# A change to a kernel

A Trainium2 kernel in Tile. Each change is traced through the code before it is run; then its result is given, and at the end why.

## The inputs

From the reference program:

~~~python
D_MODEL = 1024
BATCH = 1
SEQ = 512
DEPTH = 2
EPS = 1e-6
D_FF = 2816
Q_BLOCK = 128
NUM_BUCKETS = 32
MAX_DISTANCE = 1024
ROPE_THETA = 10000.0
NEG_BIG = -1e30
DIFF_HEADS = 4
DIFF_QK_DIM = 32
DIFF_V_DIM = 64
DIL_HEADS = 6
DIL_HEAD_DIM = 64
DIL_PATTERNS = ((128, 1), (512, 4), (2048, 16))
MLA_HEADS = 6
MLA_Q_RANK = 256
MLA_KV_RANK = 128
MLA_NOPE_DIM = 64
MLA_ROPE_DIM = 32
MLA_V_DIM = 64
DIFF_WIDTH = DIFF_HEADS * DIFF_V_DIM
DIL_WIDTH = DIL_HEADS * DIL_HEAD_DIM
MLA_WIDTH = MLA_HEADS * MLA_V_DIM
MIX_WIDTH = DIFF_WIDTH + DIL_WIDTH + MLA_WIDTH
BIAS_HEADS = DIFF_HEADS + DIL_HEADS
IN_SIZES = (DIFF_HEADS * 2 * DIFF_QK_DIM, DIFF_HEADS * 2 * DIFF_QK_DIM, DIFF_WIDTH,
            DIL_WIDTH, DIL_WIDTH, DIL_WIDTH,
            MLA_Q_RANK, MLA_KV_RANK + MLA_ROPE_DIM)
IN_WIDTH = sum(IN_SIZES)
kernel_name = 'hybrid_parallel_diff_dilated_mla_encoder'
_drawn_inputs = setup_inputs
def setup_inputs(seed: int = 0) -> dict:
    key = jax.random.key(seed)
    keys = iter(jax.random.split(key, 32))
    L = DEPTH
    def w(shape, fan_in):
        return jax.random.normal(next(keys), shape, jnp.float32) * fan_in ** -0.5
    def g(shape):
        return 1.0 + 0.05 * jax.random.normal(next(keys), shape, jnp.float32)
    return {
        'x': jax.random.normal(next(keys), (BATCH, SEQ, D_MODEL), jnp.float32),
        'rel_bias': 0.5 * jax.random.normal(next(keys), (NUM_BUCKETS, BIAS_HEADS), jnp.float32),
        'ffn1_norm': g((L, D_MODEL)),
        'ffn1_wg': w((L, D_MODEL, D_FF), D_MODEL),
        'ffn1_wu': w((L, D_MODEL, D_FF), D_MODEL),
        'ffn1_wd': w((L, D_FF, D_MODEL), D_FF),
        'mix_norm': g((L, D_MODEL)),
        'w_in': w((L, D_MODEL, IN_WIDTH), D_MODEL),
        'diff_q_norm': g((L, DIFF_QK_DIM)),
        'diff_k_norm': g((L, DIFF_QK_DIM)),
        'diff_lambda': 0.1 * jax.random.normal(next(keys), (L, 4, DIFF_QK_DIM), jnp.float32),
        'diff_subln': g((L, DIFF_V_DIM)),
        'dil_q_norm': g((L, DIL_HEAD_DIM)),
        'dil_k_norm': g((L, DIL_HEAD_DIM)),
        'mla_q_norm': g((L, MLA_Q_RANK)),
        'mla_q_up': w((L, MLA_Q_RANK, MLA_HEADS * (MLA_NOPE_DIM + MLA_ROPE_DIM)), MLA_Q_RANK),
        'mla_kv_norm': g((L, MLA_KV_RANK)),
        'mla_kv_up': w((L, MLA_KV_RANK, MLA_HEADS * (MLA_NOPE_DIM + MLA_V_DIM)), MLA_KV_RANK),
        'mla_qn': g((L, MLA_NOPE_DIM + MLA_ROPE_DIM)),
        'mla_kn': g((L, MLA_NOPE_DIM + MLA_ROPE_DIM)),
        'w_o': w((L, MIX_WIDTH, D_MODEL), MIX_WIDTH),
        'ffn2_norm': g((L, D_MODEL)),
        'ffn2_wg': w((L, D_MODEL, D_FF), D_MODEL),
        'ffn2_wu': w((L, D_MODEL, D_FF), D_MODEL),
        'ffn2_wd': w((L, D_FF, D_MODEL), D_FF),
    }
def setup_inputs(seed=0):
    import zlib
    import numpy as np
    out = dict(_drawn_inputs(seed))
    spreads = {}
    factors = {'diff_q_norm': 2.886,
     'dil_q_norm': 8.0,
     'dil_k_norm': 8.0,
     'mla_q_norm': 8.0,
     'mla_kv_norm': 7.051,
     'mla_qn': 8.0,
     'mla_kn': 8.0}
    for name, (base, spread) in spreads.items():
        noise = np.random.default_rng([zlib.crc32(name.encode()), seed]).standard_normal(out[name].shape)
        drawn = base * np.exp(spread * noise) if base else spread * noise
        out[name] = __import__('jax').numpy.asarray(drawn.astype(out[name].dtype))
    for name, factor in factors.items():
        out[name] = (out[name] * factor).astype(out[name].dtype)
    return out
~~~

## The kernel

This version passes the check below.

~~~python
import math
from contextlib import ExitStack
import numpy as np
import concourse.bass as bass
import concourse.tile as tile
from concourse import mybir
from concourse.masks import make_identity
from concourse._compat import with_exitstack
F32 = mybir.dt.float32
F32R = mybir.dt.float32r
AF = mybir.ActivationFunctionType
ALU = mybir.AluOpType
AX = mybir.AxisListType
PSUM = bass.MemoryType.PSUM
DRAM = bass.MemoryType.DRAM
P = 128
D = 1024
S = 512
L = 2
FF = 2816
KD = D // P
NT = S // P
EPS = 1e-6
BIG = 3.0e38
DIFF_H, DIL_H, MLA_H = 4, 6, 6
HEADS = DIFF_H + DIL_H
C_DQ, C_DV, C_LQ, C_LV, C_MQ = 0, 512, 768, 1536, 1920
LAG_T, LAG_AV, PREP = 2, 3, 1
FF_GROUPS = (4, 4, 4, 4, 4, 2)
@with_exitstack
def encoder_kernel(ctx: ExitStack, tc, T: dict, out):
    nc = tc.nc
    cp = ctx.enter_context(tc.tile_pool(name="cp", bufs=1))
    sb = ctx.enter_context(tc.tile_pool(name="sb", bufs=1))
    ps = ctx.enter_context(tc.tile_pool(name="ps", bufs=2, space=PSUM))
    dr = ctx.enter_context(tc.tile_pool(name="dr", bufs=1, space=DRAM))
    uid = [0]
    def nm(s):
        uid[0] += 1
        return f"{s}_{uid[0]}"
    def bank(tag):
        return ps.tile([P, 512], F32, tag=tag, bufs=PS_BUFS[tag], name=nm("ps" + tag))
    def t2k(tag, bufs, dt=F32, shape=(P, 512)):
        return sb.tile(list(shape), dt, tag=tag, bufs=bufs, name=nm(tag))
    def small(tag, shape, bufs=3):
        return sb.tile(list(shape), F32, tag=tag, bufs=bufs, name=nm(tag))
    PS_BUFS = {"A": 2, "B": 2, "C": 1, "D": 2, "E": 1}
    N_XG, N_A, N_PT, N_RAW, N_W, N_QK = 16, 6, 2, 2, 4, 8
    def split(hi, lo, src, scale=None):
        if scale is None:
            nc.scalar.activation(hi, src, AF.Copy)
            nc.vector.tensor_tensor(out=lo, in0=src, in1=hi.bitcast(F32), op=ALU.subtract)
        else:
            nc.scalar.activation(hi, src, AF.Copy, scale=scale)
            nc.vector.scalar_tensor_tensor(
                out=lo, in0=src, scalar=scale, in1=hi.bitcast(F32), op0=ALU.mult, op1=ALU.subtract
            )
    def mm3(o, a, b):
        n = len(a)
        for i in range(n):
            (ah, al), (bh, bl) = a[i], b[i]
            nc.tensor.matmul(o, ah, bh, start=(i == 0), stop=False)
            nc.tensor.matmul(o, ah, bl, start=False, stop=False)
            nc.tensor.matmul(o, al, bh, start=False, stop=(i == n - 1))
    ident = cp.tile([P, P], F32, name="ident")
    make_identity(nc, ident)
    ones = cp.tile([P, P], F32, name="ones")
    nc.vector.memset(ones, 1.0)
    nhalf = cp.tile([P, 64], F32, name="nhalf")
    nc.gpsimd.memset(nhalf, -0.5)
    def rstd(dst, ssq, n, cols):
        nc.vector.tensor_scalar(dst, ssq, 1.0 / n, EPS, op0=ALU.mult, op1=ALU.add)
        nc.gpsimd.tensor_tensor(out=dst, in0=dst, in1=nhalf[:, :cols], op=ALU.pow)
    xtok = []
    for t in range(NT):
        xt_ = sb.tile([P, D], F32, tag="whi", bufs=N_W, name=nm("xtok"))
        nc.sync.dma_start(xt_, T["x"][0, t * P:(t + 1) * P, :])
        xtok.append(xt_)
    grow = sb.tile([P, P], F32, tag="zn", bufs=3, name="grow")
    nc.vector.memset(grow, 1.0)
    G_COL = {}
    r0 = 0
    for name in ("ffn1_norm", "mix_norm", "ffn2_norm", "mla_q_norm", "mla_kv_norm"):
        n = T[name].shape[1] // P
        nc.scalar.dma_start(grow[r0:r0 + L * n, :], T[name].rearrange("l (k p) -> (l k) p", p=P))
        G_COL[name] = (r0, n)
        r0 += L * n
    for name, rep, w in (("diff_q_norm", 3, 32), ("diff_k_norm", 3, 32), ("dil_q_norm", 2, 64),
                         ("dil_k_norm", 2, 64), ("mla_qn", 1, 64), ("mla_kn", 1, 64)):
        for j in range(rep):
            nc.scalar.dma_start(grow[r0:r0 + L, j * w:(j + 1) * w], T[name][:, 0:w])
        G_COL[name] = (r0, 1)
        r0 += L
    gT = cp.tile([P, P], F32, name="gT")
    pg = bank("D")
    nc.tensor.transpose(pg[:, :P], grow, ident)
    nc.vector.tensor_copy(gT, pg[:, :P])
    def gcol(name, l, k=0):
        a, n = G_COL[name]
        c = a + l * n + k
        return gT[:, c:c + 1]
    for name, sc in (("diff_q_norm", 32 ** -0.5), ("dil_q_norm", 64 ** -0.5), ("mla_qn", 96 ** -0.5)):
        a, _ = G_COL[name]
        nc.vector.tensor_scalar(gT[:, a:a + L], gT[:, a:a + L], sc, None, op0=ALU.mult)
    xT = [cp.tile([P, S], F32, name=f"xT{k}") for k in range(KD)]
    for k in range(KD):
        px = bank("ABCD"[k % 4])
        for t in range(NT):
            nc.tensor.transpose(px[:, t * P:(t + 1) * P], xtok[t][:, k * P:(k + 1) * P], ident)
        nc.vector.tensor_copy(xT[k], px)
    def norm_operand(name, l):
        xg, sq = [], None
        for k in range(KD):
            h = t2k("xg", N_XG, F32R)
            lo = t2k("xg", N_XG, F32R)
            split(h, lo, xT[k], gcol(name, l, k))
            xg.append((h, lo))
            s_ = t2k("qk", N_QK)
            nc.scalar.activation(s_, xT[k], AF.Square)
            if k == 0:
                sq = t2k("o", 3)
                nc.gpsimd.tensor_copy(sq, s_)
            else:
                nc.gpsimd.tensor_tensor(out=sq, in0=sq, in1=s_, op=ALU.add)
        pst = bank("C")
        for t in range(NT):
            nc.tensor.matmul(pst[:, t:t + 1], sq[:, t * P:(t + 1) * P], ones[:, 0:1], start=True, stop=True)
        r = small("r", [P, NT], 2)
        rstd(r, pst[:, 0:NT], D, NT)
        return xg, r
    def row_bcast(r):
        dg = t2k("qk", N_QK)
        for t in range(NT):
            nc.vector.tensor_scalar(dg[:, t * P:(t + 1) * P], ident, r[:, t:t + 1], None, op0=ALU.mult)
        pb = bank("E")
        nc.tensor.matmul(pb, ones, dg, start=True, stop=True)
        rb = t2k("o", 3)
        nc.vector.tensor_copy(rb, pb)
        return rb
    def wload(src, shape):
        raw = sb.tile(list(shape), F32, tag="raw", bufs=N_RAW, name=nm("raw"))
        nc.sync.dma_start(raw, src)
        return raw
    def wsplit(src, shape):
        h = sb.tile(list(shape), F32R, tag="whi", bufs=N_W, name=nm("whi"))
        lo = sb.tile(list(shape), F32R, tag="wlo", bufs=N_W, name=nm("wlo"))
        split(h, lo, src)
        return h, lo
    def ffn(l, pre, last):
        xg, r = norm_operand(pre + "_norm", l)
        rb = row_bcast(r)
        wg = T[pre + "_wg"][l].rearrange("(k p) c -> p k c", p=P)
        wu = T[pre + "_wu"][l].rearrange("(k p) c -> p k c", p=P)
        wd = T[pre + "_wd"][l].rearrange("(j p) c -> p j c", p=P)
        m0 = 0
        for gi, gn in enumerate(FF_GROUPS):
            aT = []
            for m in range(m0, m0 + gn, 2):
                cols = slice(m * P, (m + 2) * P)
                rg = wload(wg[:, :, cols], [P, KD, 2 * P])
                ru = wload(wu[:, :, cols], [P, KD, 2 * P])
                for i in range(2):
                    c = slice(i * P, (i + 1) * P)
                    gh, gl = wsplit(rg[:, :, c], [P, KD, P])
                    pG = bank("A")
                    mm3(pG, [(gh[:, k, :], gl[:, k, :]) for k in range(KD)], xg)
                    uh, ul = wsplit(ru[:, :, c], [P, KD, P])
                    pU = bank("B")
                    mm3(pU, [(uh[:, k, :], ul[:, k, :]) for k in range(KD)], xg)
                    tg = t2k("qk", N_QK)
                    nc.vector.tensor_tensor(out=tg, in0=pG, in1=rb, op=ALU.mult)
                    sg = t2k("qk", N_QK)
                    nc.scalar.activation(sg, tg, AF.Silu)
                    tu = t2k("qk", N_QK)
                    nc.vector.tensor_tensor(out=tu, in0=pU, in1=rb, op=ALU.mult)
                    nc.vector.tensor_tensor(out=tu, in0=tu, in1=sg, op=ALU.mult)
                    ah = t2k("a", N_A, F32R)
                    al = t2k("a", N_A, F32R) if len(aT) < 2 else t2k("pt", N_PT, F32R)
                    split(ah, al, tu)
                    aT.append((ah, al))
            for dp in range(KD // 2):
                rw = wload(wd[:, m0:m0 + gn, 2 * dp * P:2 * (dp + 1) * P], [P, gn, 2 * P])
                for i in range(2):
                    d = 2 * dp + i
                    dh, dl = wsplit(rw[:, :, i * P:(i + 1) * P], [P, gn, P])
                    pY = bank("D")
                    mm3(pY, [(dh[:, j, :], dl[:, j, :]) for j in range(gn)], aT)
                    nc.vector.scalar_tensor_tensor(
                        out=xT[d], in0=pY, scalar=0.5, in1=xT[d], op0=ALU.mult, op1=ALU.add
                    )
                    if last and gi == len(FF_GROUPS) - 1:
                        store_out(d)
            m0 += gn
    def store_out(d):
        po = bank("C")
        for t in range(NT):
            nc.tensor.transpose(po[:, t * P:(t + 1) * P], xT[d][:, t * P:(t + 1) * P], ident)
        o = t2k("qk", N_QK)
        nc.vector.tensor_copy(o, po)
        nc.scalar.dma_start(
            out[0, :, d * P:(d + 1) * P].rearrange("(t p) c -> p t c", p=P),
            o.rearrange("p (t c) -> p t c", t=NT),
        )
    rb33 = cp.tile([33, HEADS], F32, name="rb33")
    nc.vector.memset(rb33, 0.0)
    nc.vector.memset(rb33[32:33, DIFF_H:HEADS], 1.0)
    nc.scalar.dma_start(rb33[0:32, :], T["rel_bias"])
    oh = sb.tile([33, 1024], F32, tag="raw", bufs=N_RAW, name="oh")
    nc.scalar.dma_start(oh, T["c_onehot"])
    vec = sb.tile([HEADS, 1024], F32, tag="wlo", bufs=N_W, name="vec")
    for j in range(2):
        pv = bank("C")
        nc.tensor.matmul(pv[:HEADS, :], rb33, oh[:, j * 512:(j + 1) * 512], start=True, stop=True)
        nc.vector.tensor_copy(vec[:, j * 512:(j + 1) * 512], pv[:HEADS, :])
    dvec = dr.tile([HEADS, 1024], F32, name="dvec")
    nc.scalar.dma_start(dvec, vec)
    drep = [dr.tile([P, 1024], F32, name=f"drep{h}") for h in range(HEADS)]
    for h in range(HEADS):
        nc.scalar.dma_start(drep[h], dvec[h:h + 1, :].to_broadcast([P, 1024]))
    def toeplitz(h):
        b = sb.tile([P, 896], F32, tag="toe", bufs=2, name=nm("toe"))
        nc.scalar.dma_start(b, bass.AP(drep[h].tensor, drep[h].offset + 127, [[1023, P], [1, 896]]))
        return b
    lamb = sb.tile([P, L, 4, 32], F32, tag="zn", bufs=3, name="lamb")
    nc.scalar.dma_start(lamb, T["diff_lambda"][None, :, :, :].to_broadcast([P, L, 4, 32]))
    lpr = sb.tile([P, L, 2, 32], F32, tag="zn", bufs=3, name="lpr")
    nc.vector.tensor_tensor(out=lpr, in0=lamb[:, :, 0::2, :], in1=lamb[:, :, 1::2, :], op=ALU.mult)
    ldot = cp.tile([P, L, 2], F32, name="ldot")
    nc.vector.tensor_reduce(out=ldot, in_=lpr, axis=AX.X, op=ALU.add)
    lexp = cp.tile([P, L, 2], F32, name="lexp")
    nc.scalar.activation(lexp, ldot, AF.Exp)
    nlam = cp.tile([P, L], F32, name="nlam")
    nc.vector.tensor_tensor(out=nlam, in0=lexp[:, :, 1], in1=lexp[:, :, 0], op=ALU.subtract)
    subg = cp.tile([P, L, 64], F32, name="subg")
    nc.scalar.dma_start(subg, T["diff_subln"][None, :, :].to_broadcast([P, L, 64]))
    for l in range(L):
        li = 0.8 - 0.6 * math.exp(-0.3 * (l + 1))
        nc.vector.tensor_scalar(nlam[:, l:l + 1], nlam[:, l:l + 1], -li, None, op0=ALU.add)
        nc.vector.tensor_scalar(subg[:, l, :], subg[:, l, :], 1.0 - li, None, op0=ALU.mult)
    cs = sb.tile([P, NT, 2, 16], F32, tag="zn", bufs=3, name="cs")
    nc.scalar.dma_start(cs, T["c_rope"].rearrange("(t p) a c -> p t a c", p=P))
    ropeC, ropeS = {}, {}
    for nme in ("mla_qn", "mla_kn"):
        gr = sb.tile([P, L, 32], F32, tag="zn", bufs=3, name=nm("gr"))
        nc.scalar.dma_start(gr, T[nme][None, :, 64:96].to_broadcast([P, L, 32]))
        for l in range(L):
            c_ = cp.tile([P, NT, 2, 16], F32, name=nm("rc"))
            s_ = cp.tile([P, NT, 2, 16], F32, name=nm("rs"))
            for a in range(2):
                g_ = gr[:, l, None, a * 16:(a + 1) * 16].to_broadcast([P, NT, 16])
                nc.vector.tensor_tensor(out=c_[:, :, a, :], in0=cs[:, :, 0, :], in1=g_, op=ALU.mult)
                g_ = gr[:, l, None, (1 - a) * 16:(2 - a) * 16].to_broadcast([P, NT, 16])
                nc.vector.tensor_tensor(out=s_[:, :, a, :], in0=cs[:, :, 1, :], in1=g_, op=ALU.mult)
            nc.vector.tensor_scalar(s_[:, :, 0, :], s_[:, :, 0, :], -1.0, None, op0=ALU.mult)
            ropeC[nme, l], ropeS[nme, l] = c_, s_
    def mixer(l):
        xg, r = norm_operand("mix_norm", l)
        win = T["w_in"][l].rearrange("(k p) c -> p k c", p=P)
        def project(c0, n, dst):
            wl_ = []
            def load():
                raw = wload(win[:, :, c0:c0 + n], [P, KD, n])
                for hh in range(2):
                    h, lo = wsplit(raw[:, hh * 4:(hh + 1) * 4, :], [P, 4, n])
                    wl_.extend((h[:, k, :], lo[:, k, :]) for k in range(4))
            def piece(t):
                if t == 0:
                    load()
                pp = bank("A")
                tk = slice(t * P, (t + 1) * P)
                mm3(pp[:, :n], [(a[:, tk], b[:, tk]) for a, b in xg], wl_)
                nc.scalar.activation(dst(t), pp[:, :n], AF.Copy, scale=r[:, t:t + 1])
            return [lambda t=t: piece(t) for t in range(NT)]
        def group_ssq(z, a0, ng, w, rs):
            def piece(t):
                s_ = sb.tile([P, ng, w], F32, tag="zsq", bufs=1, name=nm("zsq"))
                nc.scalar.activation(s_.rearrange("p g d -> p (g d)"), z[:, t, a0 * w:(a0 + ng) * w], AF.Square)
                nc.vector.tensor_reduce(out=rs[:, t, :], in_=s_, axis=AX.X, op=ALU.add)
            return [lambda t=t: piece(t) for t in range(NT)]
        def flat_rstd(rs, w):
            rf = rs.rearrange("p t g -> p (t g)")
            rstd(rf, rf, w, rf.shape[-1])
        def transpose4(zsel, rows, tag="C"):
            pt = bank(tag)
            for t in range(NT):
                nc.tensor.transpose(pt[:rows, t * P:(t + 1) * P], zsel(t), ident)
            return pt
        mixT = []
        def close_pair(o):
            pt = transpose4(lambda t: o[:, t, :], P)
            h = t2k("xg", N_XG, F32R)
            lo = t2k("xg", N_XG, F32R)
            split(h, lo, pt)
            mixT.append((h, lo))
        def norm_heads(z, g, w, rsg, rep):
            zn = sb.tile([P, NT, rep, w], F32, tag="zn", bufs=3, name=nm("zn"))
            for rp in range(rep):
                nc.gpsimd.tensor_tensor(
                    out=zn[:, :, rp, :], in0=z[:, :, g * w:(g + 1) * w],
                    in1=rsg.to_broadcast([P, NT, w]), op=ALU.mult,
                )
            return zn
        class Head:
            bias = None
            maps = 1
            toe = None
        zd = sb.tile([P, NT, 512], F32, tag="zd", bufs=1, name=nm("zd"))
        rsd = [small("rsd", [P, NT, 8], 2) for _ in range(2)]
        for j in range(2):
            for f in project(256 * j, 256, lambda t: zd[:, t, 256 * j:256 * (j + 1)]):
                f()
            for f in group_ssq(zd, 8 * j, 8, 32, rsd[j]):
                f()
            flat_rstd(rsd[j], 32)
        vd = sb.tile([P, NT, 256], F32, tag="v1", bufs=1, name=nm("vd"))
        for f in project(C_DV, 256, lambda t: vd[:, t, :]):
            f()
        o_cur = {}
        def pair_of(key, h):
            if h % 2 == 0:
                o_cur[key] = sb.tile([P, NT, P], F32, tag="o", bufs=3, name=nm("o"))
            return o_cur[key]
        def diff_head(h):
            hd = Head()
            hd.maps = 2
            hd.bias = h
            qk = {}
            def prep(c, j):
                g = 2 * h + c
                gname = ("diff_q_norm", "diff_k_norm")[j]
                zn = norm_heads(zd, j * 8 + g, 32, rsd[j][:, :, g:g + 1], 3)
                pt = transpose4(lambda t: zn[:, t].rearrange("p a b -> p (a b)"), 96)
                qt = t2k("qk", N_QK, F32R)
                gc = gcol(gname, l)
                nc.scalar.activation(qt[:96], pt[:96], AF.Copy, scale=gc[:96])
                b0 = 64 if j == 0 else 32
                sl = slice(b0, b0 + 32)
                nc.vector.scalar_tensor_tensor(
                    out=qt[sl], in0=pt[sl], scalar=gc[sl], in1=qt[sl].bitcast(F32),
                    op0=ALU.mult, op1=ALU.subtract,
                )
                qk[c, j] = qt
            hd.prep = [lambda c=c, j=j: prep(c, j) for c in range(2) for j in range(2)]
            def score(c, t, pS):
                nc.tensor.matmul(pS, qk[c, 0][:96, t * P:(t + 1) * P], qk[c, 1][:96, :], start=True, stop=True)
            hd.score = score
            hd.v = lambda kt: vd[:, kt, h * 64:(h + 1) * 64]
            def done(av, inv):
                o = pair_of("d", h)
                w = small("dw", [P, NT, 64], 1)
                nc.vector.tensor_tensor(out=w, in0=av, in1=inv, op=ALU.mult)
                w2 = small("dw2", [P, NT, 64], 1)
                nc.scalar.activation(w2, w, AF.Square)
                rr = small("drr", [P, NT], 2)
                nc.vector.tensor_reduce(out=rr, in_=w2, axis=AX.X, op=ALU.add)
                rstd(rr, rr, 64, NT)
                nc.vector.tensor_tensor(out=w, in0=w, in1=rr[:, :, None].to_broadcast([P, NT, 64]), op=ALU.mult)
                nc.vector.tensor_tensor(
                    out=o[:, :, (h % 2) * 64:(h % 2) * 64 + 64], in0=w,
                    in1=subg[:, l, None, :].to_broadcast([P, NT, 64]), op=ALU.mult,
                )
                if h % 2 == 1:
                    late.append(lambda: close_pair(o))
            hd.done = done
            return hd
        zl = sb.tile([P, NT, 768], F32, tag="zl", bufs=1, name=nm("zl"))
        vl = sb.tile([P, NT, 384], F32, tag="v2", bufs=1, name=nm("vl"))
        rsl = [small("rsl", [P, NT, 6], 2) for _ in range(2)]
        fill = []
        for j in range(3):
            fill += project(C_LQ + 256 * j, 256, lambda t, j=j: zl[:, t, 256 * j:256 * (j + 1)])
            if j:
                fill += group_ssq(zl, 6 * (j - 1), 6, 64, rsl[j - 1])
                fill.append(lambda j=j: flat_rstd(rsl[j - 1], 64))
        for j in range(2):
            fill += project(C_LV + 192 * j, 192, lambda t, j=j: vl[:, t, 192 * j:192 * (j + 1)])
        def scaled_out(key, h):
            def done(av, inv):
                o = pair_of(key, h)
                nc.vector.tensor_tensor(out=o[:, :, (h % 2) * 64:(h % 2) * 64 + 64], in0=av, in1=inv, op=ALU.mult)
                if h % 2 == 1:
                    late.append(lambda: close_pair(o))
            return done
        def dil_head(h):
            hd = Head()
            hd.bias = DIFF_H + h
            qk = {}
            def prep(j):
                zn = norm_heads(zl, j * 6 + h, 64, rsl[j][:, :, h:h + 1], 2)
                pt = transpose4(lambda t: zn[:, t].rearrange("p a b -> p (a b)"), P, "CA"[j])
                gc = gcol(("dil_q_norm", "dil_k_norm")[j], l)
                hi = t2k("qk", N_QK, F32R)
                if j == 0:
                    nc.scalar.activation(hi, pt, AF.Copy, scale=gc)
                    nc.vector.scalar_tensor_tensor(
                        out=hi[64:], in0=pt[64:], scalar=gc[64:], in1=hi[64:].bitcast(F32),
                        op0=ALU.mult, op1=ALU.subtract,
                    )
                    qk[0] = hi
                else:
                    lo = t2k("qk", N_QK, F32R)
                    split(hi, lo, pt, gc)
                    qk[1], qk[2] = hi, lo
            hd.prep = [lambda j=j: prep(j) for j in range(2)]
            def score(c, t, pS):
                q = qk[0][:, t * P:(t + 1) * P]
                nc.tensor.matmul(pS, q, qk[1], start=True, stop=False)
                nc.tensor.matmul(pS, q, qk[2], start=False, stop=True)
            hd.score = score
            hd.v = lambda kt: vl[:, kt, h * 64:(h + 1) * 64]
            hd.done = scaled_out("l", h)
            return hd
        zm = sb.tile([P, NT, 416], F32, tag="zm", bufs=1, name=nm("zm"))
        for j in range(2):
            fill += project(C_MQ + 208 * j, 208, lambda t, j=j: zm[:, t, 208 * j:208 * (j + 1)])
        st = small("mst", [P, 3, NT], 1)
        rqc = small("rqc", [P, 2, NT], 1)
        lat = []
        def lat_stats():
            for t in range(NT):
                for i, (a, b) in enumerate(((0, 256), (256, 384), (384, 416))):
                    s_ = sb.tile([P, 256], F32, tag="zsq", bufs=1, name=nm("zsq"))
                    nc.scalar.activation(s_[:, :b - a], zm[:, t, a:b], AF.Square, accum_out=st[:, i, t:t + 1])
            for i, n in enumerate((256, 128)):
                nc.vector.tensor_scalar(rqc[:, i, :], st[:, i, :], 1.0 / n, EPS, op0=ALU.mult, op1=ALU.add)
            rqcf = rqc.rearrange("p a t -> p (a t)")
            nc.gpsimd.tensor_tensor(out=rqcf, in0=rqcf, in1=nhalf[:, :2 * NT], op=ALU.pow)
        def lat_operand(j):
            pt = transpose4(lambda t: zm[:, t, j * P:(j + 1) * P], P)
            hi = t2k("xg", N_XG, F32R)
            lo = t2k("xg", N_XG, F32R)
            split(hi, lo, pt, gcol("mla_q_norm", l, j) if j < 2 else gcol("mla_kv_norm", l))
            lat.append((hi, lo))
        fill.append(lat_stats)
        fill += [lambda j=j: lat_operand(j) for j in range(3)]
        zq = sb.tile([P, NT, MLA_H, 96], F32, tag="zq", bufs=1, name=nm("zq"))
        vm = sb.tile([P, NT, 384], F32, tag="v1", bufs=1, name=nm("vm"))
        zk = sb.tile([P, NT, MLA_H, 64], F32, tag="zd", bufs=1, name=nm("zk"))
        rq = [small("rsq", [P, NT, 3], 2) for _ in range(2)]
        rk = small("rsk", [P, NT, MLA_H], 1)
        def q_up():
            raw = wload(T["mla_q_up"][l].rearrange("(k p) c -> p k c", p=P), [P, 2, 576])
            for j in range(2):
                h_, l_ = wsplit(raw[:, :, 288 * j:288 * (j + 1)], [P, 2, 288])
                for t in range(NT):
                    tk = slice(t * P, (t + 1) * P)
                    pp = bank("A")
                    mm3(pp[:, :288], [(lat[k][0][:, tk], lat[k][1][:, tk]) for k in range(2)],
                        [(h_[:, k, :], l_[:, k, :]) for k in range(2)])
                    nc.scalar.activation(
                        zq[:, t, 3 * j:3 * j + 3, :].rearrange("p a b -> p (a b)"), pp[:, :288], AF.Copy,
                        scale=rqc[:, 0, t:t + 1],
                    )
        def kv_up():
            raw = wload(T["mla_kv_up"][l], [P, 768])
            for j in range(2):
                h_, l_ = wsplit(raw[:, 384 * j:384 * (j + 1)], [P, 384])
                for t in range(NT):
                    tk = slice(t * P, (t + 1) * P)
                    pp = bank("A")
                    mm3(pp[:, :384], [(lat[2][0][:, tk], lat[2][1][:, tk])], [(h_, l_)])
                    p3 = pp[:, :384].rearrange("p (h c) -> p h c", h=3)
                    nc.scalar.activation(
                        zk[:, t, 3 * j:3 * j + 3, :], p3[:, :, 0:64], AF.Copy, scale=rqc[:, 1, t:t + 1]
                    )
                    nc.vector.tensor_scalar(
                        vm[:, t, 192 * j:192 * (j + 1)].rearrange("p (h c) -> p h c", h=3), p3[:, :, 64:128],
                        rqc[:, 1, t:t + 1], None, op0=ALU.mult,
                    )
        def k_ssq():
            for t in range(NT):
                s_ = sb.tile([P, MLA_H, 64], F32, tag="zsq", bufs=1, name=nm("zsq"))
                nc.scalar.activation(s_, zk[:, t], AF.Square)
                nc.vector.tensor_reduce(out=rk[:, t, :], in_=s_, axis=AX.X, op=ALU.add)
            nc.vector.tensor_tensor(
                out=rk, in0=rk, in1=st[:, 2, :][:, :, None].to_broadcast([P, NT, MLA_H]), op=ALU.add
            )
            flat_rstd(rk, 96)
        kr = small("kr", [P, NT, 32], 1)
        kr2 = small("kr2", [P, NT, 32], 1)
        def rotary():
            c_, s_ = ropeC["mla_kn", l], ropeS["mla_kn", l]
            for a in range(2):
                nc.vector.tensor_tensor(
                    out=kr2[:, :, 16 * a:16 * a + 16], in0=zm[:, :, 400 - 16 * a:416 - 16 * a], in1=s_[:, :, a, :],
                    op=ALU.mult,
                )
            nc.vector.tensor_tensor(
                out=kr, in0=zm[:, :, 384:416], in1=c_.rearrange("p t a c -> p t (a c)"), op=ALU.mult
            )
            nc.vector.tensor_tensor(out=kr, in0=kr, in1=kr2, op=ALU.add)
            c_, s_ = ropeC["mla_qn", l], ropeS["mla_qn", l]
            rot = sb.tile([P, NT, MLA_H, 32], F32, tag="toe", bufs=2, name=nm("rot"))
            for a in range(2):
                nc.vector.tensor_tensor(
                    out=rot[:, :, :, 16 * a:16 * a + 16], in0=zq[:, :, :, 80 - 16 * a:96 - 16 * a],
                    in1=s_[:, :, None, a, :].to_broadcast([P, NT, MLA_H, 16]), op=ALU.mult,
                )
            for a in range(2):
                qs = zq[:, :, :, 64 + 16 * a:80 + 16 * a]
                nc.vector.tensor_tensor(
                    out=qs, in0=qs, in1=c_[:, :, None, a, :].to_broadcast([P, NT, MLA_H, 16]), op=ALU.mult
                )
            nc.vector.tensor_tensor(out=zq[:, :, :, 64:96], in0=zq[:, :, :, 64:96], in1=rot, op=ALU.add)
        fill += [q_up, kv_up]
        for j in range(2):
            fill += group_ssq(zq.rearrange("p t h c -> p t (h c)"), 3 * j, 3, 96, rq[j])
            fill.append(lambda j=j: flat_rstd(rq[j], 96))
        fill += [k_ssq, rotary]
        def mla_head(h):
            hd = Head()
            qk = {}
            def prep(j):
                zn = sb.tile([P, NT, 96], F32, tag="zn", bufs=3, name=nm("zn"))
                if j == 0:
                    nc.gpsimd.tensor_tensor(
                        out=zn, in0=zq[:, :, h, :], in1=rq[h // 3][:, :, h % 3:h % 3 + 1].to_broadcast([P, NT, 96]),
                        op=ALU.mult,
                    )
                else:
                    nc.gpsimd.tensor_tensor(
                        out=zn[:, :, 0:64], in0=zk[:, :, h, :],
                        in1=rk[:, :, h:h + 1].to_broadcast([P, NT, 64]), op=ALU.mult,
                    )
                    nc.gpsimd.tensor_tensor(
                        out=zn[:, :, 64:96], in0=kr, in1=rk[:, :, h:h + 1].to_broadcast([P, NT, 32]), op=ALU.mult
                    )
                pt = transpose4(lambda t: zn[:, t, :], 96, "CA"[j])
                hi = t2k("qk", N_QK, F32R)
                lo = t2k("qk", N_QK, F32R)
                split(hi[:96], lo[:96], pt[:96], gcol(("mla_qn", "mla_kn")[j], l)[:96])
                qk[j] = (hi, lo)
            hd.prep = [lambda j=j: prep(j) for j in range(2)]
            def score(c, t, pS):
                tk = slice(t * P, (t + 1) * P)
                mm3(pS, [(qk[0][0][:96, tk], qk[0][1][:96, tk])], [(qk[1][0][:96, :], qk[1][1][:96, :])])
            hd.score = score
            hd.v = lambda kt: vm[:, kt, h * 64:(h + 1) * 64]
            hd.done = scaled_out("m", h)
            return hd
        late = []
        heads = [diff_head(h) for h in range(DIFF_H)] + [dil_head(h) for h in range(DIL_H)]
        heads += [mla_head(h) for h in range(MLA_H)]
        units = [(hd, t) for hd in heads for t in range(NT)]
        exps, pts = {}, {}
        def stage_score(u):
            hd, t = u
            if t == 0:
                hd.sums = [small(f"sum{c}", [P, NT], 4) for c in range(hd.maps)]
                if hd.bias is not None:
                    hd.toe = toeplitz(hd.bias)
            es = []
            for c in range(hd.maps):
                pS = bank("B")
                hd.score(c, t, pS)
                mx = small("mx", [P, 1], 8)
                e = t2k("a", N_A)
                acc = hd.sums[c][:, t:t + 1]
                if hd.toe is not None:
                    nc.vector.tensor_tensor_reduce(
                        out=e, in0=pS, in1=hd.toe[:, 384 - P * t:896 - P * t], op0=ALU.add, op1=ALU.min,
                        scale=-1.0, scalar=BIG, accum_out=mx,
                    )
                    nc.scalar.activation(e, e, AF.Exp, bias=mx, scale=-1.0, accum_out=acc)
                else:
                    nc.vector.tensor_reduce(out=mx, in_=pS, axis=AX.X, op=ALU.max, negate=True)
                    nc.scalar.activation(e, pS, AF.Exp, bias=mx, accum_out=acc)
                es.append(e)
            if hd.maps == 2:
                rec = small("rec", [P, 1], 8)
                nc.vector.reciprocal(rec, hd.sums[1][:, t:t + 1])
                nc.vector.tensor_tensor(out=rec, in0=rec, in1=hd.sums[0][:, t:t + 1], op=ALU.mult)
                nc.vector.tensor_tensor(out=rec, in0=rec, in1=nlam[:, l:l + 1], op=ALU.mult)
                nc.vector.scalar_tensor_tensor(
                    out=es[0], in0=es[1], scalar=rec, in1=es[0], op0=ALU.mult, op1=ALU.add
                )
            exps[id(hd), t] = es[0]
        def stage_transpose(u):
            hd, t = u
            e = exps.pop((id(hd), t))
            pT = bank("D")
            for kt in range(NT):
                nc.tensor.transpose(pT[:, kt * P:(kt + 1) * P], e[:, kt * P:(kt + 1) * P], ident)
            pt = t2k("pt", N_PT)
            nc.scalar.activation(pt, pT, AF.Copy)
            pts[id(hd), t] = pt
        def stage_av(u):
            hd, t = u
            if t == 0:
                hd.av = bank("E")
            pt = pts.pop((id(hd), t))
            for kt in range(NT):
                nc.tensor.matmul(
                    hd.av[:, t * 64:(t + 1) * 64], pt[:, kt * P:(kt + 1) * P], hd.v(kt),
                    start=(kt == 0), stop=(kt == NT - 1),
                )
            if t == NT - 1:
                inv = small("inv", [P, NT])
                nc.vector.reciprocal(inv, hd.sums[0])
                hd.done(hd.av[:, :256].rearrange("p (t d) -> p t d", t=NT), inv[:, :, None].to_broadcast([P, NT, 64]))
        for f in heads[0].prep:
            f()
        n_diff = DIFF_H * NT
        total_fill = len(fill)
        for i in range(len(units) + LAG_AV):
            if i < len(units):
                hd, t = units[i]
                hi_ = heads.index(hd)
                stage_score(units[i])
                if hi_ + 1 < len(heads):
                    nx = heads[hi_ + 1].prep
                    for k in range(min(t * PREP, len(nx)), min((t + 1) * PREP, len(nx))):
                        nx[k]()
            if 0 <= i - LAG_T < len(units):
                stage_transpose(units[i - LAG_T])
            if 0 <= i - LAG_AV < len(units):
                stage_av(units[i - LAG_AV])
            if i < n_diff - NT:
                k0, k1 = (total_fill * j // (n_diff - NT) for j in (i, i + 1))
                for f in fill[k0:k1]:
                    f()
            elif late:
                late.pop(0)()
        while late:
            late.pop(0)()
        wo = T["w_o"][l].rearrange("(k p) c -> p k c", p=P)
        for dp in range(KD // 2):
            rw = wload(wo[:, :, 2 * dp * P:2 * (dp + 1) * P], [P, KD, 2 * P])
            for i in range(2):
                d = 2 * dp + i
                wh, wl_ = wsplit(rw[:, :, i * P:(i + 1) * P], [P, KD, P])
                pY = bank("A")
                mm3(pY, [(wh[:, k, :], wl_[:, k, :]) for k in range(KD)], mixT)
                nc.vector.tensor_tensor(out=xT[d], in0=pY, in1=xT[d], op=ALU.add)
    ctx.enter_context(tc.manual_schedule(engines={mybir.EngineType.SP}))
    for l in range(L):
        ffn(l, "ffn1", False)
        mixer(l)
        ffn(l, "ffn2", l == L - 1)
def _shape_constants():
    rel = np.arange(1024) - 511
    n = np.abs(rel)
    nf = np.maximum(n, 1).astype(np.float32)
    large = 8 + (np.log(nf / np.float32(8)) / np.float32(math.log(128.0)) * np.float32(8)).astype(np.int32)
    large = np.minimum(large, 15)
    bucket = np.where(rel > 0, 16, 0) + np.where(n < 8, n, large)
    onehot = np.zeros((33, 1024), np.float32)
    onehot[bucket, np.arange(1024)] = 1.0
    mult = (n <= 64).astype(int) + ((n <= 256) & (rel % 4 == 0)) + (rel % 16 == 0)
    onehot[32] = np.where(mult > 0, np.log(np.maximum(mult, 1)), -1e30).astype(np.float32)
    half = np.arange(16, dtype=np.float32) / np.float32(16)
    inv = np.float32(10000.0) ** (-half)
    ang = np.arange(S, dtype=np.float32)[:, None] * inv[None, :]
    rope = np.stack([np.cos(ang), np.sin(ang)], axis=1).astype(np.float32)
    return {"c_onehot": onehot, "c_rope": rope}
_INS = ['x', 'rel_bias', 'ffn1_norm', 'ffn1_wg', 'ffn1_wu', 'ffn1_wd', 'mix_norm', 'w_in',
        'diff_q_norm', 'diff_k_norm', 'diff_lambda', 'diff_subln', 'dil_q_norm', 'dil_k_norm',
        'mla_q_norm', 'mla_q_up', 'mla_kv_norm', 'mla_kv_up', 'mla_qn', 'mla_kn', 'w_o',
        'ffn2_norm', 'ffn2_wg', 'ffn2_wu', 'ffn2_wd']
_OUTS = [((1, S, D), 'float32')]
def kernel(**inputs):
    import concourse.bacc as _bacc
    from concourse.bass_utils import run_bass_kernel_spmd as _run
    nc = _bacc.Bacc("TRN2", target_bir_lowering=False, num_devices=1)
    arrays, args = {}, {}
    given = [(n, np.ascontiguousarray(inputs[n])) for n in _INS] + list(_shape_constants().items())
    for name, a in given:
        arrays[f"in_{name}_dram"] = a
        args[name] = nc.dram_tensor(
            f"in_{name}_dram", a.shape, mybir.dt.from_np(a.dtype), kind="ExternalInput"
        ).ap()
    outs = [
        nc.dram_tensor(f"out_{i}_dram", shape, mybir.dt.from_np(np.dtype(dt)), kind="ExternalOutput").ap()
        for i, (shape, dt) in enumerate(_OUTS)
    ]
    with tile.TileContext(nc) as tc:
        encoder_kernel(tc, args, outs[0])
    r = _run(nc, [arrays], core_ids=[0])
    got = tuple(r.results[0][f"out_{i}_dram"] for i in range(len(_OUTS)))
    return got[0]
~~~

## The check

Each version is built for the chip and then run in the instruction-level simulator with its race detector on. The run must end, and the outputs must be finite and agree with the reference within bounds. A version can fail by a data race, a semaphore race, a deadlock, NaN or inf, wrong values, a read of memory that it has not written, or a refusal by the build. The simulator fills memory that was never written with NaN and refuses most reads of bytes that still belong to an earlier tile. Tile gives a tile its slot at its first write; tiles of one tag take their slots in the order in which the code first writes them, while other ready work may be reordered; a deadlock over slots is found when the kernel is built.

## Change 1, to the kernel above

~~~diff
--- before.py
+++ after.py
@@ -26,7 +26,7 @@
 HEADS = DIFF_H + DIL_H
 C_DQ, C_DV, C_LQ, C_LV, C_MQ = 0, 512, 768, 1536, 1920
 LAG_T, LAG_AV, PREP = 2, 3, 1
-FF_GROUPS = (4, 4, 4, 4, 4, 2)
+FF_GROUPS = (2, 4, 4, 4, 4, 4)
 @with_exitstack
 def encoder_kernel(ctx: ExitStack, tc, T: dict, out):
     nc = tc.nc
@@ -152,32 +152,28 @@
         wg = T[pre + "_wg"][l].rearrange("(k p) c -> p k c", p=P)
         wu = T[pre + "_wu"][l].rearrange("(k p) c -> p k c", p=P)
         wd = T[pre + "_wd"][l].rearrange("(j p) c -> p j c", p=P)
-        m0 = 0
-        for gi, gn in enumerate(FF_GROUPS):
-            aT = []
-            for m in range(m0, m0 + gn, 2):
-                cols = slice(m * P, (m + 2) * P)
-                rg = wload(wg[:, :, cols], [P, KD, 2 * P])
-                ru = wload(wu[:, :, cols], [P, KD, 2 * P])
-                for i in range(2):
-                    c = slice(i * P, (i + 1) * P)
-                    gh, gl = wsplit(rg[:, :, c], [P, KD, P])
-                    pG = bank("A")
-                    mm3(pG, [(gh[:, k, :], gl[:, k, :]) for k in range(KD)], xg)
-                    uh, ul = wsplit(ru[:, :, c], [P, KD, P])
-                    pU = bank("B")
-                    mm3(pU, [(uh[:, k, :], ul[:, k, :]) for k in range(KD)], xg)
-                    tg = t2k("qk", N_QK)
-                    nc.vector.tensor_tensor(out=tg, in0=pG, in1=rb, op=ALU.mult)
-                    sg = t2k("qk", N_QK)
-                    nc.scalar.activation(sg, tg, AF.Silu)
-                    tu = t2k("qk", N_QK)
-                    nc.vector.tensor_tensor(out=tu, in0=pU, in1=rb, op=ALU.mult)
-                    nc.vector.tensor_tensor(out=tu, in0=tu, in1=sg, op=ALU.mult)
-                    ah = t2k("a", N_A, F32R)
-                    al = t2k("a", N_A, F32R) if len(aT) < 2 else t2k("pt", N_PT, F32R)
-                    split(ah, al, tu)
-                    aT.append((ah, al))
+        def gate_up(m, raws, aT):
+            i = m % 2
+            c = slice(i * P, (i + 1) * P)
+            rg, ru = raws
+            gh, gl = wsplit(rg[:, :, c], [P, KD, P])
+            pG = bank("A")
+            mm3(pG, [(gh[:, k, :], gl[:, k, :]) for k in range(KD)], xg)
+            uh, ul = wsplit(ru[:, :, c], [P, KD, P])
+            pU = bank("B")
+            mm3(pU, [(uh[:, k, :], ul[:, k, :]) for k in range(KD)], xg)
+            tg = t2k("qk", N_QK)
+            nc.vector.tensor_tensor(out=tg, in0=pG, in1=rb, op=ALU.mult)
+            sg = t2k("qk", N_QK)
+            nc.scalar.activation(sg, tg, AF.Silu)
+            tu = t2k("qk", N_QK)
+            nc.vector.tensor_tensor(out=tu, in0=pU, in1=rb, op=ALU.mult)
+            nc.vector.tensor_tensor(out=tu, in0=tu, in1=sg, op=ALU.mult)
+            ah = t2k("a", N_A, F32R)
+            al = t2k("a", N_A, F32R) if len(aT) < 2 else t2k("pt", N_PT, F32R)
+            split(ah, al, tu)
+            aT.append((ah, al))
+        def down(m0, gn, aT, final):
             for dp in range(KD // 2):
                 rw = wload(wd[:, m0:m0 + gn, 2 * dp * P:2 * (dp + 1) * P], [P, gn, 2 * P])
                 for i in range(2):
@@ -188,11 +184,24 @@
                     nc.vector.scalar_tensor_tensor(
                         out=xT[d], in0=pY, scalar=0.5, in1=xT[d], op0=ALU.mult, op1=ALU.add
                     )
-                    if last and gi == len(FF_GROUPS) - 1:
+                    if final and last:
                         store_out(d)
+        m0, pending = 0, None
+        for gn in FF_GROUPS:
+            aT = []
+            for m in range(m0, m0 + gn):
+                if m % 2 == 0:
+                    cols = slice(m * P, (m + 2) * P)
+                    raws = (wload(wg[:, :, cols], [P, KD, 2 * P]), wload(wu[:, :, cols], [P, KD, 2 * P]))
+                gate_up(m, raws, aT)
+                if pending is not None:
+                    down(*pending, False)
+                    pending = None
+            pending = (m0, gn, aT)
             m0 += gn
+        down(*pending, True)
     def store_out(d):
-        po = bank("C")
+        po = bank("ABCE"[d % 4])
         for t in range(NT):
             nc.tensor.transpose(po[:, t * P:(t + 1) * P], xT[d][:, t * P:(t + 1) * P], ident)
         o = t2k("qk", N_QK)
@@ -201,58 +210,59 @@
             out[0, :, d * P:(d + 1) * P].rearrange("(t p) c -> p t c", p=P),
             o.rearrange("p (t c) -> p t c", t=NT),
         )
-    rb33 = cp.tile([33, HEADS], F32, name="rb33")
-    nc.vector.memset(rb33, 0.0)
-    nc.vector.memset(rb33[32:33, DIFF_H:HEADS], 1.0)
-    nc.scalar.dma_start(rb33[0:32, :], T["rel_bias"])
-    oh = sb.tile([33, 1024], F32, tag="raw", bufs=N_RAW, name="oh")
-    nc.scalar.dma_start(oh, T["c_onehot"])
-    vec = sb.tile([HEADS, 1024], F32, tag="wlo", bufs=N_W, name="vec")
-    for j in range(2):
-        pv = bank("C")
-        nc.tensor.matmul(pv[:HEADS, :], rb33, oh[:, j * 512:(j + 1) * 512], start=True, stop=True)
-        nc.vector.tensor_copy(vec[:, j * 512:(j + 1) * 512], pv[:HEADS, :])
-    dvec = dr.tile([HEADS, 1024], F32, name="dvec")
-    nc.scalar.dma_start(dvec, vec)
-    drep = [dr.tile([P, 1024], F32, name=f"drep{h}") for h in range(HEADS)]
-    for h in range(HEADS):
-        nc.scalar.dma_start(drep[h], dvec[h:h + 1, :].to_broadcast([P, 1024]))
+    drep, ropeC, ropeS = [], {}, {}
+    nlam = cp.tile([P, L], F32, name="nlam")
+    subg = cp.tile([P, L, 64], F32, name="subg")
+    def setup():
+        rb33 = cp.tile([33, HEADS], F32, name="rb33")
+        nc.vector.memset(rb33, 0.0)
+        nc.vector.memset(rb33[32:33, DIFF_H:HEADS], 1.0)
+        nc.scalar.dma_start(rb33[0:32, :], T["rel_bias"])
+        oh = sb.tile([33, 1024], F32, tag="zl", bufs=1, name="oh")
+        nc.scalar.dma_start(oh, T["c_onehot"])
+        vec = sb.tile([HEADS, 1024], F32, tag="zq", bufs=1, name="vec")
+        for j in range(2):
+            pv = bank("C")
+            nc.tensor.matmul(pv[:HEADS, :], rb33, oh[:, j * 512:(j + 1) * 512], start=True, stop=True)
+            nc.vector.tensor_copy(vec[:, j * 512:(j + 1) * 512], pv[:HEADS, :])
+        dvec = dr.tile([HEADS, 1024], F32, name="dvec")
+        nc.scalar.dma_start(dvec, vec)
+        drep.extend(dr.tile([P, 1024], F32, name=f"drep{h}") for h in range(HEADS))
+        for h in range(HEADS):
+            nc.scalar.dma_start(drep[h], dvec[h:h + 1, :].to_broadcast([P, 1024]))
+        lamb = sb.tile([P, L, 4, 32], F32, tag="zn", bufs=3, name="lamb")
+        nc.scalar.dma_start(lamb, T["diff_lambda"][None, :, :, :].to_broadcast([P, L, 4, 32]))
+        lpr = sb.tile([P, L, 2, 32], F32, tag="zn", bufs=3, name="lpr")
+        nc.vector.tensor_tensor(out=lpr, in0=lamb[:, :, 0::2, :], in1=lamb[:, :, 1::2, :], op=ALU.mult)
+        ldot = cp.tile([P, L, 2], F32, name="ldot")
+        nc.vector.tensor_reduce(out=ldot, in_=lpr, axis=AX.X, op=ALU.add)
+        lexp = cp.tile([P, L, 2], F32, name="lexp")
+        nc.scalar.activation(lexp, ldot, AF.Exp)
+        nc.vector.tensor_tensor(out=nlam, in0=lexp[:, :, 1], in1=lexp[:, :, 0], op=ALU.subtract)
+        nc.scalar.dma_start(subg, T["diff_subln"][None, :, :].to_broadcast([P, L, 64]))
+        for l in range(L):
+            li = 0.8 - 0.6 * math.exp(-0.3 * (l + 1))
+            nc.vector.tensor_scalar(nlam[:, l:l + 1], nlam[:, l:l + 1], -li, None, op0=ALU.add)
+            nc.vector.tensor_scalar(subg[:, l, :], subg[:, l, :], 1.0 - li, None, op0=ALU.mult)
+        cs = sb.tile([P, NT, 2, 16], F32, tag="zn", bufs=3, name="cs")
+        nc.scalar.dma_start(cs, T["c_rope"].rearrange("(t p) a c -> p t a c", p=P))
+        for nme in ("mla_qn", "mla_kn"):
+            gr = sb.tile([P, L, 32], F32, tag="zn", bufs=3, name=nm("gr"))
+            nc.scalar.dma_start(gr, T[nme][None, :, 64:96].to_broadcast([P, L, 32]))
+            for l in range(L):
+                c_ = cp.tile([P, NT, 2, 16], F32, name=nm("rc"))
+                s_ = cp.tile([P, NT, 2, 16], F32, name=nm("rs"))
+                for a in range(2):
+                    g_ = gr[:, l, None, a * 16:(a + 1) * 16].to_broadcast([P, NT, 16])
+                    nc.vector.tensor_tensor(out=c_[:, :, a, :], in0=cs[:, :, 0, :], in1=g_, op=ALU.mult)
+                    g_ = gr[:, l, None, (1 - a) * 16:(2 - a) * 16].to_broadcast([P, NT, 16])
+                    nc.vector.tensor_tensor(out=s_[:, :, a, :], in0=cs[:, :, 1, :], in1=g_, op=ALU.mult)
+                nc.vector.tensor_scalar(s_[:, :, 0, :], s_[:, :, 0, :], -1.0, None, op0=ALU.mult)
+                ropeC[nme, l], ropeS[nme, l] = c_, s_
     def toeplitz(h):
         b = sb.tile([P, 896], F32, tag="toe", bufs=2, name=nm("toe"))
         nc.scalar.dma_start(b, bass.AP(drep[h].tensor, drep[h].offset + 127, [[1023, P], [1, 896]]))
         return b
-    lamb = sb.tile([P, L, 4, 32], F32, tag="zn", bufs=3, name="lamb")
-    nc.scalar.dma_start(lamb, T["diff_lambda"][None, :, :, :].to_broadcast([P, L, 4, 32]))
-    lpr = sb.tile([P, L, 2, 32], F32, tag="zn", bufs=3, name="lpr")
-    nc.vector.tensor_tensor(out=lpr, in0=lamb[:, :, 0::2, :], in1=lamb[:, :, 1::2, :], op=ALU.mult)
-    ldot = cp.tile([P, L, 2], F32, name="ldot")
-    nc.vector.tensor_reduce(out=ldot, in_=lpr, axis=AX.X, op=ALU.add)
-    lexp = cp.tile([P, L, 2], F32, name="lexp")
-    nc.scalar.activation(lexp, ldot, AF.Exp)
-    nlam = cp.tile([P, L], F32, name="nlam")
-    nc.vector.tensor_tensor(out=nlam, in0=lexp[:, :, 1], in1=lexp[:, :, 0], op=ALU.subtract)
-    subg = cp.tile([P, L, 64], F32, name="subg")
-    nc.scalar.dma_start(subg, T["diff_subln"][None, :, :].to_broadcast([P, L, 64]))
-    for l in range(L):
-        li = 0.8 - 0.6 * math.exp(-0.3 * (l + 1))
-        nc.vector.tensor_scalar(nlam[:, l:l + 1], nlam[:, l:l + 1], -li, None, op0=ALU.add)
-        nc.vector.tensor_scalar(subg[:, l, :], subg[:, l, :], 1.0 - li, None, op0=ALU.mult)
-    cs = sb.tile([P, NT, 2, 16], F32, tag="zn", bufs=3, name="cs")
-    nc.scalar.dma_start(cs, T["c_rope"].rearrange("(t p) a c -> p t a c", p=P))
-    ropeC, ropeS = {}, {}
-    for nme in ("mla_qn", "mla_kn"):
-        gr = sb.tile([P, L, 32], F32, tag="zn", bufs=3, name=nm("gr"))
-        nc.scalar.dma_start(gr, T[nme][None, :, 64:96].to_broadcast([P, L, 32]))
-        for l in range(L):
-            c_ = cp.tile([P, NT, 2, 16], F32, name=nm("rc"))
-            s_ = cp.tile([P, NT, 2, 16], F32, name=nm("rs"))
-            for a in range(2):
-                g_ = gr[:, l, None, a * 16:(a + 1) * 16].to_broadcast([P, NT, 16])
-                nc.vector.tensor_tensor(out=c_[:, :, a, :], in0=cs[:, :, 0, :], in1=g_, op=ALU.mult)
-                g_ = gr[:, l, None, (1 - a) * 16:(2 - a) * 16].to_broadcast([P, NT, 16])
-                nc.vector.tensor_tensor(out=s_[:, :, a, :], in0=cs[:, :, 1, :], in1=g_, op=ALU.mult)
-            nc.vector.tensor_scalar(s_[:, :, 0, :], s_[:, :, 0, :], -1.0, None, op0=ALU.mult)
-            ropeC[nme, l], ropeS[nme, l] = c_, s_
     def mixer(l):
         xg, r = norm_operand("mix_norm", l)
         win = T["w_in"][l].rearrange("(k p) c -> p k c", p=P)
@@ -635,6 +645,8 @@
     ctx.enter_context(tc.manual_schedule(engines={mybir.EngineType.SP}))
     for l in range(L):
         ffn(l, "ffn1", False)
+        if l == 0:
+            setup()
         mixer(l)
         ffn(l, "ffn2", l == L - 1)
 def _shape_constants():
~~~

### Trace

1. Hunks in order.
 - `FF_GROUPS` becomes `(2, 4, 4, 4, 4, 4)`: the sum is still 22, and the short group moves to the front.
 - `ffn` is cut into `gate_up(m, raws, aT)` and `down(m0, gn, aT, final)`. `down` of a group is now called after the first `gate_up` of the next group. Tags touched: raw (2 slots), whi and wlo (4 each), a (6), pt (2), qk (8), banks A, B, D.
 - `store_out` takes `bank("ABCE"[d % 4])` in place of C.
 - The constants move into `setup()`, called after `ffn1` of layer 0. `oh` goes from raw to tag zl, `vec` from wlo to tag zq. `nlam`, `subg` and the dictionaries are made before it.
 - The main loop calls `setup()` when `l == 0`.

2. Group arithmetic. m0 takes 0, 2, 6, 10, 14, 18, all even. The pair load runs at even m, `i = m % 2` picks the half, and `raws` set at m is still bound at m+1. The last group covers 18..21, so columns end at 22*128 = 2816. The weight indices of `wd[:, m0:m0 + gn, ...]` match aT's length of gn. Indices are sound.

3. Does `last` or `final` alter the output stage? `down(*pending, True)` runs only for the final group, and `final and last` holds only in the last call of `ffn`. By then every earlier `down` has been issued, so xT[d] has all its additions. `down(*pending, False)` unpacks three values plus False, four parameters. This closes.

4. Tag a across the new order. Group 0 has two members: 4 a tiles. m=2 takes `ah` and `al` from a, which fills 6 of 6. Then `down(0, 2, ...)` frees the first 4. In a four-member group the count is 4 + 2 = 6 a tiles and 2 pt tiles. The next group's first `split(ah, al, tu)` then needs an a slot while the preceding aT is held until `down`, which stands later in the code. Is that a cycle? `down` needs raw, whi, wlo and bank D, and none of its tiles follows an a tile within its own tag. The blocked split holds only `tu` of qk (and nothing in A or B, since pG and pU are already read). Only SP is under `manual_schedule`, so other ready work on the Scalar and Vector queues may be ordered ahead of the split. Taken alone, tag a gives a stall, not a cycle.

5. Tag raw, 2 slots, walked by hand from the start of `ffn1`.
 - m=0: `rg`, `ru` take raw slots 0 and 1. `gate_up(0)` reads columns 0..127 of both, and `gate_up(1)` reads columns 128..255 of both. After `gate_up(1)` both can be released. pending is None throughout, then becomes (0, 2, aT).
 - m=2: `raws = (wload(...), wload(...))` gives rg2 and ru2, which take the two slots. `gate_up(2)` has i=0 and reads only `rg[:, :, 0:128]` and `ru[:, :, 0:128]`.
 - pending is not None, so `down(0, 2, aT, False)` comes next. Its first line is `rw = wload(wd[...])`, a third raw tile, with both slots held by rg2 and ru2.
 - m=3: `gate_up(3)`, the last reader of rg2 and ru2, stands after the whole of `down` in the code.
 The question is then whether m=3's reads can go ahead of `down`'s load.

6. What `gate_up(3)` needs in order to read rg2: `gh, gl = wsplit(rg[:, :, c], ...)`. The reading instruction is `nc.scalar.activation(hi, src, AF.Copy)` and it is the first write of a tile of tag whi. Tiles of one tag are first written in code order. Between the `uh` of m=2 and the `gh` of m=3 stand the 8 `dh` tiles of `down(0, 2, ...)` (4 values of dp, 2 of i), all of tag whi. So the `gh` of m=3 cannot be written before every `dh` is.

7. What the first `dh` needs: `wsplit(rw[:, :, i * P:(i + 1) * P], ...)` reads `rw`. The load of `rw` needs a raw slot. The oldest raw tile alive is rg2, released only after its last accessor, the m=3 split. The chain:
 - `rw` load waits for the release of rg2;
 - that release waits for the split of `gh` at m=3;
 - that split waits, by the order of tag whi, for the `dh` of dp=0;
 - that `dh` waits for the `rw` load.
 The chain is closed. The four whi slots do not matter: even with all free, the order within the tag holds it. ru2 gives the same chain through `uh` of m=3. The `gl` and `dl` tiles of tag wlo repeat it.

8. Can `rw` be loaded ahead of rg2 and ru2? Both are of tag raw and rg2, ru2 precede it, and SP, which issues them through `nc.sync.dma_start`, is kept in code order by `manual_schedule(engines={mybir.EngineType.SP})`. So no. In the former order all of a group's `rg`/`ru` splits preceded `rw`, and each raw tile's last reader stood ahead of the first write that needed its slot; two slots were enough then.

9. Does this depend on timing? No slot count or engine speed enters. It is met at the first transition, m=2 of `ffn1` of layer 0, on every schedule that keeps the order within tags.

10. The remaining hunks, briefly.
 - `oh` in zl: 1024*4 = 4096 bytes against 4*768*4 = 12288. `vec` in zq: 4096 against 4*6*96*4 = 9216. Both tags are first used by `mixer` after `setup()`, and their readers (the two matmuls, the `dvec` store) do not wait on the mixer.
 - `drep`, `ropeC`, `ropeS`, `nlam`, `subg` are read only in `mixer`, which follows `setup()` at l=0. `drep.extend(...)` fills the list that `toeplitz` closes over.
 - `setup()` allocates from cp with distinct names, as `nm` makes rc and rs unique. The zn tag still holds lamb, lpr, cs, gr and gr in turn with 3 slots: the second gr needs lpr's slot or an older one, whose readers (`tensor_reduce`) stand earlier. cs stays alive through both gr loops and fits.
 - `bank("ABCE"[d % 4])`: A, B, C, E are single 2 KiB banks read by `nc.vector.tensor_copy(o, po)`. No DMA or GpSimd touches PSUM, in line with the Trainium skill's page on PSUM. Bank totals remain 2+2+1+2+1 = 8.

11. Weighing. One fault was found, and it is certain: a cycle between raw (2 slots, both held by a half-consumed weight pair) and whi (written in code order), met in the first feed-forward layer. It arises over slots, so it is expected to be reported while the kernel is built, before any value is computed. The move of the constants and the change of banks offer nothing that would come earlier. The forecast is a deadlock.

Verdict before the run: it deadlocks (chance of passing: 4 in 100).

### Result

The version deadlocked.

~~~text
DeadlockException: Deadlock detected!
Tile raw_81_458 (needed by I-459, InstDMACopy from kernel.py::142) is waiting for a slot of tag 'raw' of pool 'sb' (bufs=2); all of that tag's slots are held by raw_68_385, raw_69_387.
Tile toe_758_4373 (needed by I-4374, InstDMACopy from kernel.py::264) is waiting for a slot of tag 'toe' of pool 'sb' (bufs=2); all of that tag's slots are held by toe_583_3256, toe_663_3754.
If the tiles on a line above must be live at the same time, raise bufs= for their tag or give some of them another tag.
  line 688, in kernel: with tile.TileContext(nc) as tc:
~~~

## Trying a fix

Steps 5 to 8 found it: `raw_81` is the `rw` of `down(0, 2, ...)`, and `raw_68` and `raw_69` are the half-read `rg` and `ru` of m=2. The repair must finish both halves before `down`. The toe line follows from the stalled layer.

~~~diff
--- before.py
+++ after.py
@@ -195,5 +195,5 @@
                     raws = (wload(wg[:, :, cols], [P, KD, 2 * P]), wload(wu[:, :, cols], [P, KD, 2 * P]))
                 gate_up(m, raws, aT)
-                if pending is not None:
+                if pending is not None and m % 2 == 1:
                     down(*pending, False)
                     pending = None
~~~

Both weight halves are now split ahead of every `rw`, so raw drains with its 2 slots; a third slot would cost 8 KiB per partition. Two members of the next group, not one, may now wait for a slots that `down` frees. Their `tu` tiles and temporaries take at most 6 of 8 qk slots, and `down` needs neither a nor qk. A stall there should not close a cycle. Hidden scheduling limits remain the chief risk. Chance of passing: 87 in 100.

The patched version passed the check.

The run bears out the cycle and, as `toe` was not edited, that the `toe` line was a consequence. The patched version was not run on a chip. The patch cures the fault for the check; `down` now follows two `gate_up` calls instead of one. "must finish both halves" is too strong: `rw` under a tag idle in `ffn` would also break the chain. "needs neither `a` nor `qk`" holds of every `down` that a next group waits on; the last `down` of the kernel takes `qk` tiles in `store_out`. The bank and `setup()` hunks were never tested alone.

## Why change 1 failed

The deciding rule is the check's: tiles of one tag are first written in code order. A load may therefore not stand before the last reader of the slots it needs when that reader's own first write must follow a tile made from the load. The passing kernel had the same two `raw` slots, and was protected because every pair of a group was split before its `rw`.

On a chip. The build stops while the instructions are being ordered, so no program exists and nothing reaches a chip.

The trace in hindsight. The forecast of a deadlock was right, and steps 5 to 7 decided it. The message does not print the `whi` link of step 7, but the patched version, which puts both halves' splits first, agrees with it.

Step 10 is false in "are read only in `mixer`": `setup()` itself reads `nlam`, `subg` and the `s_` tiles of `ropeS` in its in-place `tensor_scalar` calls. Its conclusion does not depend on that. Step 9 is false in "No slot count or engine speed enters": engine speed plays no part, but the two slots of `raw` do, since a third would have been free for `rw` and the chain of step 7 would not have closed.

The doubt about tag `a` in step 4 is settled for the patched version, which passed. There, m=3 also comes before `down`, so eight `a` tiles are asked of six slots at the first transition, and the build still finds an order.

To carry over. When a software-pipelined loop moves one stage's load in front of the last reader of a tile of the load's own tag, count that tag's live tiles at the new call, and check whether the late reader writes a tag whose earlier tiles need the blocked load.
